# A change to a kernel

A Trainium2 kernel in raw Bass. Each change is traced through the code before it is run; then its result is given, and at the end why.

## The inputs

From the reference program:

~~~python
D_MODEL = 1024
BATCH = 1
SEQ = 1024
DEPTH = 1
DEC_BATCH = 8
DEC_SEQ = 1
PAST_LEN = 256
PAGE_SIZE = 128
POOL_WINDOWS = (2, 4, 8, 16)
POOL_GROUPS = 4
POOL_GROUP = D_MODEL // 8
POOL_WIDTH = POOL_GROUPS * POOL_GROUP
POOL_BUF = max(POOL_WINDOWS) - 1
CHUNK = 128
SG_GROUPS = 4
SG_GROUP = D_MODEL // 8
SG_WIDTH = SG_GROUPS * SG_GROUP
SB_HEADS = 8
SB_HEAD_DIM = D_MODEL // 16
SB_WIDTH = SB_HEADS * SB_HEAD_DIM
SB_BLOCK = 128
SB_SCALE = SB_HEAD_DIM ** -0.5
SB_BIAS_INIT = -5.0
N_BRANCH = 3
BRANCH_WIDTH = 512
IN_SPLITS = (POOL_WIDTH,
             POOL_WIDTH + SG_WIDTH,
             POOL_WIDTH + 2 * SG_WIDTH,
             POOL_WIDTH + 2 * SG_WIDTH + SB_WIDTH,
             POOL_WIDTH + 2 * SG_WIDTH + 2 * SB_WIDTH,
             POOL_WIDTH + 2 * SG_WIDTH + 3 * SB_WIDTH)
IN_WIDTH = IN_SPLITS[-1] + N_BRANCH * D_MODEL
FFN_DIM = ((8 * D_MODEL // 3 + 127) // 128) * 128
CONV_WIDTH = 3
EPS = 1e-6
_drawn_inputs = setup_inputs
def setup_inputs(seed: int = 0) -> dict:
    key = jax.random.key(seed)
    ks = jax.random.split(key, 23)
    n_pages = PAST_LEN // PAGE_SIZE
    n_used = DEC_BATCH * n_pages
    n_pool = n_used + n_used // 4
    def nrm(k, shape, scale):
        return jax.random.normal(k, shape, jnp.float32) * scale
    def gain(k):
        return 1.0 + nrm(k, (DEPTH, D_MODEL), 0.05)
    page_table = jax.random.permutation(ks[5], n_pool)[:n_used].reshape(DEC_BATCH, n_pages).astype(jnp.int32)
    return {
        'x_prompt': nrm(ks[0], (BATCH, SEQ, D_MODEL), 1.0),
        'x_sample': nrm(ks[1], (DEC_BATCH, DEC_SEQ, D_MODEL), 1.0),
        'state_pool': nrm(ks[2], (DEPTH, DEC_BATCH, POOL_BUF, POOL_WIDTH), 1.0),
        'cache_k': nrm(ks[3], (DEPTH, n_pool, PAGE_SIZE, SB_HEADS, SB_HEAD_DIM), 1.0),
        'cache_v': nrm(ks[4], (DEPTH, n_pool, PAGE_SIZE, SB_HEADS, SB_HEAD_DIM), 1.0),
        'page_table': page_table,
        'state_conv': nrm(ks[6], (DEPTH, DEC_BATCH, CONV_WIDTH - 1, 2 * FFN_DIM), 1.0),
        'norm_mix_pre': gain(ks[7]),
        'norm_mix_post': gain(ks[8]),
        'norm_ffn_pre': gain(ks[9]),
        'norm_ffn_post': gain(ks[10]),
        'w_in': nrm(ks[11], (DEPTH, D_MODEL, IN_WIDTH), D_MODEL ** -0.5),
        'pool_w': nrm(ks[12], (DEPTH, POOL_GROUPS, POOL_GROUP, POOL_GROUP), POOL_GROUP ** -0.5),
        'pool_scale': 1.0 + nrm(ks[13], (DEPTH, POOL_WIDTH), 0.05),
        'sg_w': nrm(ks[14], (DEPTH, SG_GROUPS, CHUNK, CHUNK), CHUNK ** -0.5),
        'sg_b': 1.0 + nrm(ks[15], (DEPTH, SG_GROUPS, CHUNK), 0.05),
        'sb_bias': SB_BIAS_INIT + nrm(ks[22], (DEPTH, SB_HEADS), 0.1),
        'w_branch': nrm(ks[16], (DEPTH, N_BRANCH, BRANCH_WIDTH, D_MODEL), BRANCH_WIDTH ** -0.5),
        'w_out': nrm(ks[17], (DEPTH, D_MODEL, D_MODEL), D_MODEL ** -0.5),
        'w_up': nrm(ks[18], (DEPTH, D_MODEL, 2 * FFN_DIM), D_MODEL ** -0.5),
        'conv_w': nrm(ks[19], (DEPTH, CONV_WIDTH, 2 * FFN_DIM), CONV_WIDTH ** -0.5),
        'conv_b': nrm(ks[20], (DEPTH, 2 * FFN_DIM), 0.02),
        'w_down': nrm(ks[21], (DEPTH, FFN_DIM, D_MODEL), FFN_DIM ** -0.5),
    }
def setup_inputs(seed=0):
    import zlib
    import numpy as np
    out = dict(_drawn_inputs(seed))
    spreads = {}
    factors = {'sb_bias': 8.0, 'conv_b': 3.374}
    for name, (base, spread) in spreads.items():
        noise = np.random.default_rng([zlib.crc32(name.encode()), seed]).standard_normal(out[name].shape)
        drawn = base * np.exp(spread * noise) if base else spread * noise
        out[name] = __import__('jax').numpy.asarray(drawn.astype(out[name].dtype))
    for name, factor in factors.items():
        out[name] = (out[name] * factor).astype(out[name].dtype)
    return out
~~~

## The kernel

This version passes the check below. Parts that the changes do not touch are left out, as marked.

~~~python
from contextlib import ExitStack
import concourse.bass as bass
from concourse import mybir
F32 = mybir.dt.float32
F32R = mybir.dt.float32r
BF16 = mybir.dt.bfloat16
I32 = mybir.dt.int32
ALU = mybir.AluOpType
ACT = mybir.ActivationFunctionType
AX_X = mybir.AxisListType.X
P = 128
def build(nc, x_prompt, x_sample, state_pool, cache_k, cache_v, page_table, state_conv,
# ... lines 13 to 17 left out
    TP = x_prompt.shape[1]
    NS = x_sample.shape[0]
    T = TP + NS
    NCH = 3
    CH = T // NCH
    KT = D // P
# ... lines 24 to 33 left out
    FT = F // P
# ... lines 35 to 39 left out
    TAIL = 2 + NS
# ... lines 41 to 54 left out
    U_UP, U_DOWN = [], []
# ... lines 56 to 70 left out
    def freed(stage, par, k):
        return k + (USES[stage][par] + 1)
# ... lines 73 to 95 left out
    with ctx:
        def sb(name, shape, dt=F32, scope=ctx):
            return scope.enter_context(nc.sbuf_tensor(name, shape, dt))
# ... lines 99 to 103 left out
        h_hi = sb("h_hi", [P, KT, T], F32R)
        h_lo = sb("h_lo", [P, KT, T], F32R)
        stage = [sb(f"stage{i}", [P, KT, P]) for i in range(2)]
        w_hi = [sb(f"w_hi{i}", [P, KT, P], F32R) for i in range(2)]
        w_lo = [sb(f"w_lo{i}", [P, KT, P], F32R) for i in range(2)]
        ident = sb("ident", [P, P])
        ones = sb("ones", [P, P])
# ... lines 111 to 114 left out
        NORM_COLS = 3 * KT + SG
        par_t = sb("par_t", [P, NORM_COLS + 4 * 2 * FT])
        g_post, g_ffn, g_fpost = (par_t[:, n * KT:(n + 1) * KT] for n in range(3))
        a_scale = par_t[:, 3 * KT:NORM_COLS]
        conv_par = par_t[:, NORM_COLS:].rearrange("p (j f) -> p j f", j=4)
# ... lines 120 to 125 left out
        tails = sb("tails", [P, 2 * FT, TAIL])
# ... lines 127 to 137 left out
        rstd, ss_acc, sq = (w[:, 0:T] for w in work)
# ... lines 139 to 172 left out
        trunk = sb("trunk", [P, KT, T])
        s_mix = ExitStack()
        y_hi = sb("y_hi", [P, BT, T], F32R, s_mix)
        y_lo = sb("y_lo", [P, BT, T], F32R, s_mix)
        a_raw = sb("a_raw", [P, SG, PAD + T], F32, s_mix)
# ... lines 178 to 186 left out
        spat = sb("spat", [P, SG, T], F32, s_mix)
# ... lines 188 to 194 left out
        vsg_f = [work[2][:, 0:T], sb("vsg_f1", [P, T], F32, s_sg)[:, :]]
        s_sg.close()
        s_gate = ExitStack()
        gate = [sb(f"gate{i}", [P, T], F32, s_gate) for i in range(2)]
        s_gate.close()
        s_mix.close()
# ... lines 201 to 207 stand in the diff
        s_res.close()
        s_ffn = ExitStack()
        GMAX = max(n for _, n in FFN_GROUPS)
        g_hi = sb("g_hi", [P, GMAX, T], F32R, s_ffn)
        g_lo = sb("g_lo", [P, GMAX, T], F32R, s_ffn)
        up = [sb(f"up{i}", [P, T], F32, s_ffn) for i in range(2)]
        conv = [sb(f"conv{i}", [P, T], F32, s_ffn) for i in range(2)]
        s_ffn.close()
        ps_all = [ctx.enter_context(nc.psum_tensor(f"ps{i}", [P, NCH, 512], F32)) for i in range(2)]
        misc_t = ctx.enter_context(nc.psum_tensor("misc", [P, 2 * 512], F32))
        ps = [t[:, :, 0:CH] for t in ps_all]
        ps_flat = [t[:, :, :].rearrange("p a b -> p (a b)") for t in ps_all]
        misc = misc_t[:, :]
        banks = [ps_all[i // NCH][:, i % NCH, :] for i in range(2 * NCH)]
        NZ = 5
        in_ps = [misc, ps_flat[1][:, 0:D]]
# ... lines 224 to 228 left out
        def chunks(ap):
            return ap.rearrange("p (a b) -> p a b", a=NCH)
        def last_cols(par, n):
            return ps_all[par][:, NCH - 1, CH - n:CH]
        cols = [slice(c * CH, (c + 1) * CH) for c in range(NCH)]
        XT_HALF = NT // 2
        XT_GROUPS = [(half, k) for half in range(2) for k in range(KT)] + [(2, 0)]
        M_PARTS = [(u, c) for u in (KT - 4, KT - 3) for c in range(NCH)]
        M_PARTS += [(u, c) for c in range(NCH) for u in (KT - 2, KT - 1)]
        XT_AFTER = [range(min(2 * n, len(XT_GROUPS)), min(2 * n + 2, len(XT_GROUPS))) for n in range(len(M_PARTS))]
        SUMS0 = KT - 1
        SUMS1 = 2 * KT + 2 * (NCH - 1) - 1
        F_PARTS = [(u, c) for c in range(NCH) for u in (KT - 2, KT - 1)]
        ROW_GROUPS = 2 * FT // 4
        ROWS_AFTER = [range(min(2 * n + 1, ROW_GROUPS), min(2 * n + 3, ROW_GROUPS)) for n in range(len(F_PARTS))]
# ... lines 244 to 249 stand in the diff
                                       for w in (w_in, w_out, w_up, w_down))
        wbr_v = w_branch.rearrange("o b (k p) n -> p (o b) k n", p=P)
        sems = {}
        def sem(name):
# ... lines 254 to 257 left out
        ps_free = [sem("ps_free0"), sem("ps_free1")]
# ... lines 259 to 264 left out
        (
            params_in, gpre_in, consts, par_ps, par_sb, ss_made, std_made, rs_made, xn_made, xt_ps,
            h_hi_made, w_hi_made, w_lo_made, unit_done, biasp_made, q_hi_made, kf_made, k_hi_made,
            ktok_ps, ktok_made, vtok_ps, vtok_made, small_ps, small_made, tok_out, z_ready,
            abs_made, e_made, l_ready, spat_biased, q_pads, x1t_ps, x1t_sb, fg_made, spn_ready, hi_ready, sp_ready, sums_made, cum_ready,
            att_ready, pv_done, yc_hi_made, yc_made, pad_zero, own_mask, own_made, dec_o_ps, xg_ps,
            xg_sb, part_ps, msq_made, ssm_ps, ln_made, rm_made, rx_made, x1_even, x1_odd, xsq_made,
            sx_used, fpart_ps, f_summed, fsq_made, ssf_ps, rf_made, y_even, y_odd, stack_in, a_ps,
            a_out, tail_cols, st_in, pt_in, sgw_masked, sg_ps, sg_sb, vsgtok_ps, vsgtok_made,
# ... lines 274 to 280 stand in the diff
            "params_in", "gpre_in", "consts", "par_ps", "par_sb", "ss_made", "std_made", "rs_made",
            "xn_made", "xt_ps", "h_hi_made", "w_hi_made", "w_lo_made", "unit_done", "biasp_made",
            "q_hi_made", "kf_made", "k_hi_made", "ktok_ps", "ktok_made", "vtok_ps", "vtok_made",
            "small_ps", "small_made", "tok_out", "z_ready", "abs_made", "e_made", "l_ready", "spat_biased", "q_pads", "x1t_ps", "x1t_sb", "fg_made",
            "spn_ready", "hi_ready", "sp_ready", "sums_made", "cum_ready", "att_ready", "pv_done",
            "yc_hi_made", "yc_made", "pad_zero", "own_mask", "own_made", "dec_o_ps", "xg_ps",
            "xg_sb", "part_ps", "msq_made", "ssm_ps", "ln_made", "rm_made", "rx_made", "x1_even",
            "x1_odd", "xsq_made", "sx_used", "fpart_ps", "f_summed", "fsq_made", "ssf_ps",
            "rf_made", "y_even", "y_odd", "stack_in", "a_ps", "a_out", "tail_cols", "st_in",
            "pt_in", "sgw_masked", "sg_ps", "sg_sb", "vsgtok_ps", "vsgtok_made", "mixed_ps",
            "spat_made", "kq_made", "zd_made", "zb_made", "dec_abs", "dec_e", "dec_l", "dec_sp",
# ... lines 292 to 298 stand in the diff
                 (pv_done, 2), (tok_out, 16), (yc_made, 1), (small_made, 2), (mix_made, 2), (g_made, 1),
                 (ss_added, 1), (ss_made, 1)]
        TOK_DMAS = 7
# ... lines 302 to 308 left out
        y_banks = [ps_flat[0][:, 0:D], ps_flat[1][:, 0:D], misc]
        yt_buf = {0: y_banks[1], 1: misc, 5: y_banks[0], 6: y_banks[1], 7: misc, 8: y_banks[0],
                  2: y_banks[1], 3: misc, 4: y_banks[0]}
# ... lines 312 to 315 left out
        dec_rows = misc[0:NS * H, 0:HP * P]
        dec_o = misc[:, 512:512 + HP * NS].rearrange("p (a b) -> p a b", a=HP)
        block = ctx.enter_context(nc.Block())
        @block.sync
        def _(sp):
            for s, n in BEGIN:
                sp.sem_inc(s, n)
            def fetch(u, par, src):
                sp.wait_ge(w_lo_made, u + 1)
                sp.dma_start(stage[par][:, 0:src.shape[1], :], src).then_inc(w_landed[par], 16)
# ... lines 326 to 353 left out
            def stack_pair(p):
# ... lines 355 to 357 left out
                sp.wait_ge(ps_free[1], p + freed("att", 1, 1))
# ... lines 359 to 474 left out
        def _(pool):
# ... lines 476 to 511 left out
            with pool.Fori(0, HP) as p:
                for j in range(2):
                    split_hi(j, p * 32 + 32, p * 4 + (2 + j))
                for c, (hh, kb, q0, W, top, last) in enumerate(CHUNKS):
# ... lines 516 to 518 left out
                    nc.gpsimd.tensor_scalar(s_hi[c % 4][:, 0:W], sums[c % 2][:, 0:W], 1.0, 0.0,
                                            ALU.mult, ALU.add).then_inc(hi_ready, 1)
# ... lines 521 to 545 left out
            def window_step(g, m):
# ... lines 547 to 552 left out
                nc.gpsimd.tensor_tensor(win[m % 2][:, PAD:PAD + TP], src[:, PAD:PAD + TP],
                                        src[:, PAD - 2 ** m:PAD + TP - 2 ** m], ALU.add).then_inc(win_step, 1)
            def gate_bias(g):
                pool.wait_ge(spat_made, g + 1)
                rows = spat[:, g, 0:TP].rearrange("p (n t) -> p n t", n=NT)
                nc.gpsimd.tensor_tensor(rows, rows, sgb_all[:, g, :].unsqueeze(1).to_broadcast([P, NT, P]), ALU.add
# ... lines 559 to 561 left out
            for n in range(2 * KT):
                split_hi(n % 2, 16 * (U_MIXC // 2 + 2 + n // 2), U_MIXC + 2 + n)
                for g, m in WINDOWS_AFTER.get(n, []):
                    window_step(g, m)
# ... lines 566 to 571 stand in the diff
                    if c == 0 and k == 0:
# ... lines 573 to 581 stand in the diff
                    pool.wait_ge(yr_made, c * KT + k + 1)
                    if c == 0 and k == 0:
                        pool.wait_ge(x1r_in, 16)
                    nc.gpsimd.tensor_tensor(trunk[:, k, part], trunk[:, k, part], x1_back[:, k, part], ALU.add
                                            ).then_inc(y_even, 1)
            pool.wait_ge(yt_left, 3)
            nc.gpsimd.tensor_tensor(y_s, y_s, x1_s, ALU.add).then_inc(y_even, 1)
        @block.scalar
        def _(act):
# ... lines 591 to 594 left out
            for b in range(len(IN_BATCHES) + 1):
                if b < len(IN_BATCHES):
# ... lines 597 to 604 left out
                    A(std[0:m, n0_:n1_], ss[0:m, n0_:n1_], ACT.Sqrt, bias=eps[0:m, :], scale=1.0 / D
                      ).then_inc(std_made, 1)
                for n in (IN_BATCHES[b - 1] if b > 0 else []):
                    m = P if n < NT else NS
                    act.wait_ge(xt_ps, n + 1)
                    A(h_hi[:, :, n * P:n * P + m],
                      in_ps[n % 2][:, 0:KT * m].rearrange("p (k t) -> p k t", k=KT), ACT.Copy).then_inc(h_hi_made, 1)
            act.wait_ge(par_ps, 1)
            A(par_t[:, :], misc[:, 0:PAR_COLS], ACT.Copy).then_inc(par_sb, 1)
            A(conv_st[:, 0:ST0, :, :].rearrange("p f b j -> p (f b j)"),
              misc[:, ST_AT:ST_AT + ST0 * 2 * NS], ACT.Copy).then_inc(par_sb, 1)
            A(conv_st[:, ST0:, :, :].rearrange("p f b j -> p (f b j)"),
              misc[:, 512:512 + (2 * FT - ST0) * 2 * NS], ACT.Copy).then_inc(par_sb, 1)
            act.preload_act_table_set("natural_log_exp_and_others")
            with act.Fori(0, HP) as p:
                act.wait_ge(unit_done, p * 4 + 1)
                A(q_dec[:, :], last_cols(0, NS), ACT.Copy, scale=SCALE)
                for hh, r in enumerate(HEAD_ROWS):
                    A(chunks(q_st[hh][r, :]), ps[0][r], ACT.Copy, scale=SCALE).then_inc(q_hi_made, 1)
                act.wait_ge(unit_done, p * 4 + 2)
                A(chunks(k_f[:, :]), ps[1], ACT.Copy).then_inc(kf_made, 1)
                for hh, r in enumerate(HEAD_ROWS):
                    A(chunks(k_st[hh][r, :]), ps[1][r], ACT.Copy).then_inc(k_hi_made, 1)
                act.wait_ge(unit_done, p * 4 + 3)
                A(chunks(v_f[:, :]), ps[0], ACT.Copy).then_inc(ps_free[0], 1)
                act.wait_ge(biasp_made, p * 2 + 2)
                def soft_abs(c):
# ... lines 632 to 635 left out
                    A(zl[c % 4][:, 0:W], z_bank[c][:, 0:W], ACT.Abs, bias=bias_p[:, hh:hh + 1]).then_inc(abs_made, 1)
                def soft_exp(c):
                    t = zl[c % 4][:, 0:CHUNKS[c][3]]
                    act.wait_ge(abs_made, p * NCK + (c + 1))
                    A(t, t, ACT.Exp, scale=-1.0).then_inc(e_made, 1)
                def soft_ln(c):
                    t = zl[c % 4][:, 0:CHUNKS[c][3]]
                    act.wait_ge(e_made, p * NCK + (c + 1))
                    A(t, t, ACT.Ln, bias=ones[:, 0:1]).then_inc(l_ready, 1)
# ... lines 645 to 673 left out
            def vsg_out(g):
                par = g % 2
# ... lines 676 to 681 left out
                A(spat[:, g, TP:T], last_cols(par, NS), ACT.Identity, bias=b0[:, g:g + 1],
                  scale=w00[:, g:g + 1]).then_inc(ps_free[par], 1)
# ... lines 684 to 707 left out
            A(sgv_tok[:, :], banks[4][0:NS, 0:SG * P], ACT.Copy).then_inc(sgv_sb, 1)
            mix_out(3)
            act.wait_ge(dec_o_ps, 1)
            A(y_hi[:, :, TP:T], dec_o, ACT.Copy).then_inc(ydec_hi, 1)
            act.preload_act_table_set("sigmoid_and_others")
            def gates(name, first, adds):
                with act.Fori(0, KT // 2) as i:
                    for k in range(2):
                        act.wait_ge(unit_done, i * 4 + (first + 2 * k + 1))
                        if adds is None:
                            act.wait_ge(ps_free[1], i * 2 + freed(name, 1, k - 1))
                        else:
                            act.wait_ge(mix_made, i * 2 + (adds + k + 1))
                        A(chunks(gate[k][:, :]), ps[0], ACT.Sigmoid).then_inc(ps_free[0], 1)
            gates("mixc", U_MIXC, None)
            for g in range(SG):
                act.wait_ge(ya_ps, g + 1)
                A(chunks(y_hi[:, g, :]), ps[g % 2], ACT.Copy, scale=a_scale[:, g:g + 1]).then_inc(y_hi_made, 1)
            gates("mixa", U_MIXA, 0)
            with act.Fori(0, SG // 2) as i:
                for k in range(2):
                    act.wait_ge(ps_free[k], i + freed("u", k, 1))
# ... lines 730 to 732 left out
            act.wait_ge(unit_done, U_OUT - 1)
            with act.Fori(0, KT) as k:
                act.wait_ge(mix_made, k + (2 + KT + 1))
                A(h_hi[:, bass.ds(k, 1), :], trunk[:, bass.ds(k, 1), :], ACT.Copy).then_inc(mhi_made, 1)
            act.preload_act_table_set("natural_log_exp_and_others")
            act.wait_ge(m_split, KT)
            act.dma_start(xr_tok[:, 0:NT, :], x_prompt.rearrange("o (n q) d -> q (o n) d", q=P)).then_inc(xr_in, 16)
            act.dma_start(xr_tok[0:NS, NT, :], x_sample.rearrange("b t d -> (b t) d")).then_inc(xr_in, 16)
            def m_out(i, k):
                t = bass.ds(i * 2 + k, 1)
                act.wait_ge(unit_done, i * 2 + (U_OUT + k + 1))
                A(trunk[:, t, :].rearrange("p o (a b) -> p (o a) b", a=NCH), ps[k], ACT.Copy, scale=g_post[:, t])
                act.wait_ge(ss_added, i * 2 + (k + 1))
                A(chunks(sq), ps[k], ACT.Square).then_inc(ps_free[k], 1)
            def x_out(first, end):
                for n in range(first, min(end, len(XT_GROUPS))):
                    half, k = XT_GROUPS[n]
                    src = misc[:, (n % 2) * 512:(n % 2 + 1) * 512]
                    act.wait_ge(xg_ps, n + 1)
                    if half < 2:
                        A(x_t[:, k, half * 512:(half + 1) * 512], src, ACT.Copy).then_inc(xg_sb, 1)
                    else:
                        A(x_t[:, :, TP:T], src[:, 0:KT * NS].rearrange("p (k b) -> p k b", k=KT), ACT.Copy
                          ).then_inc(xg_sb, 1)
            def m_part_out(n):
                u, c = M_PARTS[6 + n]
                if c < NCH - 1:
                    act.wait_ge(part_ps, n + 1)
                else:
                    act.wait_ge(unit_done, U_OUT + u + 1)
                A(trunk[:, u, cols[c]], ps[u % 2][:, c, :], ACT.Copy, scale=g_post[:, u:u + 1])
                if n >= 3:
                    act.wait_ge(ss_added, SUMS0 + (n - 2))
                A(m_sq[n % 3][:, :], ps[u % 2][:, c, :], ACT.Square).then_inc(msq_made, 1)
            def rstd_of(c, made, step, psum):
# ... lines 768 to 793 stand in the diff
            x_out(0, 6)
            m_out(KT // 2 - 2, 0)
            x_out(6, 10)
            x_out(10, 12)
            m_out(KT // 2 - 2, 1)
            m_part_out(0)
            x_out(12, 14)
            m_part_out(1)
            x_out(14, 16)
# ... lines 803 to 836 stand in the diff
                    A(g_hi[:, bass.ds(j, 1), :].rearrange("p o t -> p (o t)"), conv[0][:, :], ACT.Copy
                      ).then_inc(g_hi_made, 1)
                if g == 0:
                    act.wait_ge(x1_out, 16)
                    with act.Fori(0, KT // 2) as i:
                        for k in range(2):
                            act.wait_ge(unit_done, i * 2 + (U_DOWN[g] + k + 1))
                            A(trunk[:, bass.ds(i * 2 + k, 1), :].rearrange("p o (a b) -> p (o a) b", a=NCH),
                              ps[k], ACT.Copy).then_inc(ps_free[k], 1)
            act.preload_act_table_set("natural_log_exp_and_others")
            def late_gain(k):
                if k < KT - 2:
                    act.wait_ge(sq_made, k + 1)
                else:
                    act.wait_ge(fsq_made, len(F_PARTS) - KT + k + 1)
                A(trunk[:, k, late], trunk[:, k, late], ACT.Copy, scale=g_fpost[:, k:k + 1]).then_inc(fg_made, 1)
            def x1_tokens_out(g):
# ... lines 854 to 857 left out
                A(dst, misc[0:m, half * 512:(half + 1) * 512], ACT.Copy).then_inc(x1t_sb, 1)
            for n in range(KT - 2):
                i, k = divmod(n, 2)
                act.wait_ge(ps_free[k], i + freed(LAST_DOWN, k, 1))
                act.wait_ge(ss_added, n + (SUMS0 + 6))
                A(sq, trunk[:, n, :], ACT.Square).then_inc(sq_made, 1)
# ... lines 864 to 874 left out
            def f_square(n):
                u, c = F_PARTS[n]
                act.wait_ge(f_summed, n + 1)
                if n >= 3:
                    act.wait_ge(ss_added, SUMS1 + (n - 2))
                A(m_sq[n % 3][:, :], trunk[:, u, cols[c]], ACT.Square).then_inc(fsq_made, 1)
# ... lines 881 to 883 left out
            def y_out(n):
                act.wait_ge(yt_ps, Y_ORDER.index(n) + 1)
                if n >= 4:
                    act.wait_ge(y_out_done[n % 4], 16 * (n // 4))
                A(y_tok[:, n % 4, :], yt_buf[n], ACT.Copy).then_inc(yt_left, 1)
# ... lines 889 to 918 left out
        def _(dve):
            V = nc.vector
            def split_lo(par, u):
                dve.wait_ge(w_hi_made, u + 1)
                V.tensor_tensor(w_lo[par][:, :, :], stage[par][:, :, :], w_hi[par][:, :, :].bitcast(F32),
                                ALU.subtract).then_inc(w_lo_made, 1)
# ... lines 925 to 1073 left out
            def pooled(g):
# ... lines 1075 to 1077 left out
                V.tensor_tensor(edge[:, 0:w - 1], s[:, 0:w - 1], inv_cnt[:, 0:w - 1], ALU.mult).then_inc(pool_edge, 1)
                dve.wait_ge(pool_edge, 2 * g + 1)
                V.tensor_tensor(edge[:, 0:w - 1], edge[:, 0:w - 1], a[:, 0:w - 1], ALU.subtract).then_inc(pool_edge, 1)
                dve.wait_ge(pool_edge, 2 * g + 2)
                V.scalar_tensor_tensor(a, s, 1.0 / w, a, ALU.mult, ALU.subtract).then_inc(pool_d, 1)
# ... lines 1083 to 1086 left out
                V.tensor_reduce(pre[:, :], pool_st[:, g, :].rearrange("p (b j) -> p b j", b=NS)[:, :, PB - (w - 1):PB],
                                AX_X, ALU.add).then_inc(pool_pre, 1)
                dve.wait_ge(pool_pre, 2 * g + 1)
                V.tensor_tensor(pre[:, :], pre[:, :], ad, ALU.add).then_inc(pool_pre, 1)
                dve.wait_ge(pool_pre, 2 * g + 2)
                V.scalar_tensor_tensor(ad, pre[:, :], 1.0 / w, ad, ALU.mult, ALU.subtract).then_inc(pool_d, 1)
# ... lines 1093 to 1097 left out
            for g in range(SG):
                dve.wait_ge(y_hi_made, g + 1)
                V.scalar_tensor_tensor(chunks(y_lo[:, g, :]), ps[g % 2], a_scale[:, g:g + 1],
                                       chunks(y_hi[:, g, :]).bitcast(F32), ALU.mult, ALU.subtract
                                       ).then_inc(ps_free[g % 2], 1)
            mix("mixa", U_MIXA, 0)
            dve.wait_ge(spat_biased, SG)
            with dve.Fori(0, SG // 2) as i:
                for k in range(2):
                    g = bass.ds(i * 2 + k, 1)
                    sv = spat[:, g, :].rearrange("p o (a b) -> p (o a) b", a=NCH)
                    dve.wait_ge(unit_done, i * 2 + (U_U + k + 1))
                    V.tensor_tensor(sv, ps[k], sv, ALU.mult).then_inc(ps_free[k], 1)
                    split_lo(k, i * 2 + (U_U + k + 2))
                    dve.wait_ge(y_hi_made, i * 2 + (SG + k + 1))
                    V.tensor_tensor(y_lo[:, g, :], spat[:, g, :], y_hi[:, g, :].bitcast(F32), ALU.subtract
# ... lines 1114 to 1122 left out
            with dve.Fori(0, KT // 2 - 1) as i:
                for k in range(2):
                    split_lo(k, i * 2 + (U_OUT + k + 2))
                    dve.wait_ge(ps_free[k], i + freed("out", k, 1))
                    dve.wait_ge(ss_added, i * 2 + (k + 1))
                    V.tensor_tensor(ss_acc, ss_acc, sq, ALU.add).then_inc(ss_added, 1)
            def add_part_squares(c):
                for n in (2 * c, 2 * c + 1):
                    dve.wait_ge(msq_made, n + 1)
# ... lines 1132 to 1173 stand in the diff
                with dve.Fori(0, size) as j:
                    for k in range(2):
# ... lines 1176 to 1183 stand in the diff
                                               conv_par[:, 1, f], c[:, TP:T], ALU.mult, ALU.add).then_inc(conv_step, 1)
                        dve.wait_ge(conv_step, s0 + 1)
                        V.scalar_tensor_tensor(c[:, 2:TP], x[:, 0:TP - 2], conv_par[:, 0, f], c[:, 2:TP],
                                               ALU.mult, ALU.add).then_inc(conv_step, 1)
                        dve.wait_ge(conv_step, s0 + 2)
                        V.scalar_tensor_tensor(c[:, TP:T], conv_st[:, f, :, 0].rearrange("p o b -> p (o b)"),
                                               conv_par[:, 0, f], c[:, TP:T], ALU.mult, ALU.add).then_inc(conv_step, 1)
                    dve.wait_ge(gelu_made, j + (f0 + 1))
                    dve.wait_ge(conv_step, j * 8 + (8 * f0 + 8))
                    V.tensor_tensor(conv[0][:, :], conv[0][:, :], conv[1][:, :], ALU.mult).then_inc(gv_made, 1)
                    dve.wait_ge(g_hi_made, j + (f0 + 1))
                    V.tensor_tensor(g_lo[:, bass.ds(j, 1), :].rearrange("p o t -> p (o t)"), conv[0][:, :],
                                    g_hi[:, bass.ds(j, 1), :].rearrange("p o t -> p (o t)").bitcast(F32),
                                    ALU.subtract).then_inc(g_made, 1)
                name = f"down{g}"
                if g > 0:
                    for k in range(2):
                        dve.wait_ge(ps_free[k], freed(f"down{g - 1}", k, KT // 2))
# ... lines 1202 to 1204 left out
                with dve.Fori(0, KT // 2 - last_group) as i:
                    for k in range(2):
                        if g > 0:
                            t = trunk[:, bass.ds(i * 2 + k, 1), :].rearrange("p o (a b) -> p (o a) b", a=NCH)
                            dve.wait_ge(unit_done, i * 2 + (U_DOWN[g] + k + 1))
                            V.tensor_tensor(t, ps[k], t, ALU.add).then_inc(ps_free[k], 1)
                        split_lo(k, i * 2 + (U_DOWN[g] + k + 2))
                        if last_group:
                            dve.wait_ge(sq_made, i * 2 + (k + 1))
                            dve.wait_ge(ss_added, i * 2 + (SUMS0 + 6 + k))
                            V.tensor_tensor(ss_acc, ss_acc, sq, ALU.add).then_inc(ss_added, 1)
            def sum_part(n):
# ... lines 1217 to 1219 left out
                else:
                    dve.wait_ge(unit_done, U_DOWN[-1] + u + 1)
                V.tensor_tensor(trunk[:, u, cols[c]], ps[u % 2][:, c, :], trunk[:, u, cols[c]], ALU.add
                                ).then_inc(f_summed, 1)
            def add_f_square(n):
                c = F_PARTS[n][1]
                dve.wait_ge(fsq_made, n + 1)
                dve.wait_ge(ss_added, SUMS1 + n)
                V.tensor_tensor(ss_acc[:, cols[c]], ss_acc[:, cols[c]], m_sq[n % 3][:, :], ALU.add
                                ).then_inc(ss_added, 1)
            def last_residual(c, first, end):
# ... lines 1231 to 1233 left out
                for k in range(first, end):
                    V.scalar_tensor_tensor(trunk[:, k, part], trunk[:, k, part], g_fpost[:, k:k + 1],
                                           rstd[:, part], ALU.mult, ALU.mult).then_inc(yr_made, 1)
# ... lines 1237 to 1240 left out
            def late_tokens(n):
# ... lines 1242 to 1244 left out
                dve.wait_ge(yt_ps, Y_ORDER.index(n) + 1)
# ... lines 1246 to 1270 left out
        def _(pe):
            M = nc.tensor.matmul
# ... lines 1273 to 1287 left out
            def column_products(out, par, c, xs, first, count):
                n = 3 * len(xs)
                for i in range(first, first + count):
                    x_hi, x_lo = xs[i // 3]
                    w, x = ((w_lo, x_hi), (w_hi, x_lo), (w_hi, x_hi))[i % 3]
                    t = M(out, w[par][:, i // 3, :], x[:, c * CH:(c + 1) * CH], start=(i == 0), stop=(i == n - 1),
                          skip_group_check=True)
                return t
            hs = [(h_hi[:, k, :], h_lo[:, k, :]) for k in range(KT)]
            ys = [(y_hi[:, k, :], y_lo[:, k, :]) for k in range(BT)]
            pe.wait_ge(consts, NCONST + 5)
            FIRST_Q = {4: (0, 0, KT), 5: (0, KT, KT), 6: (0, 2 * KT, KT),
                       7: (1, 0, 3 * KT // 2), 8: (1, 3 * KT // 2, 3 * KT // 2)}
            for n in range(NT + 1):
# ... lines 1302 to 1308 left out
                if n in FIRST_Q:
                    c, first, count = FIRST_Q[n]
# ... lines 1311 to 1328 left out
            with pe.Fori(0, HP) as p:
# ... lines 1330 to 1333 left out
                def scores(c):
                    hh, kb, q0, W, top, last = CHUNKS[c]
                    z = z_bank[c][:, 0:W]
                    M(z, k_st[hh][:, kb * P:(kb + 1) * P], q_lo[hh][:, q0:q0 + W], start=True, stop=False,
                      skip_group_check=True)
                    t = M(z, k_st[hh][:, kb * P:(kb + 1) * P], q_st[hh][:, q0:q0 + W], start=False, stop=True,
                          skip_group_check=True)
# ... lines 1341 to 1343 left out
                def softplus_sums(c):
# ... lines 1345 to 1349 left out
                    if not top:
                        Wb = CHUNKS[c - 1][3]
                        M(z[:, W - Wb:W], neg_rest[:, :], s_lo[(c - 1) % 4][:, 0:Wb], start=False, stop=False,
                          skip_group_check=True)
                        t = M(z[:, W - Wb:W], neg_rest[:, :], s_hi[(c - 1) % 4][:, 0:Wb], start=False, stop=True,
                              skip_group_check=True)
                    t.then_inc(cum_ready, 1)
                def values(c):
# ... lines 1358 to 1362 left out
                    M(misc[:, q0:q0 + W], v_tok[:, kb, :], att[c % 2][:, 0:W], start=top, stop=last,
                      skip_group_check=True).then_inc(pv_done, 1)
# ... lines 1365 to 1465 left out
            M(dec_sums[:, 0:half], neg_tri[:, :].bitcast(F32), sp_d[:, half:], start=False, stop=False,
              skip_group_check=True)
            M(dec_sums[:, 0:half], neg_rest[:, :].bitcast(F32), sp_d[:, half:], start=False, stop=True,
              skip_group_check=True).then_inc(dec_cum, 1)
# ... lines 1470 to 1495 left out
            for g in range(SG):
                pe.wait_ge(pool_d, 3 * SG)
                pe.wait_ge(ps_free[g % 2], freed("pool", g % 2, g // 2))
# ... lines 1499 to 1502 left out
            branch("mixa", U_MIXA, lambda: [pe.wait_ge(ps_free[k], freed("mixa", k, 0)) for k in range(2)])
            with pe.Fori(0, SG // 2) as i:
                for k in range(2):
                    unit(i * 2 + (U_U + k), k, i + freed("u", k, 0), hs)
            branch("mixb", U_MIXB, lambda: pe.wait_ge(yb_made, SG))
            first_three = [(k, par) for par in range(2) for k in range(3)]
            last_two = [(k, par) for par in range(2) for k in (KT - 2, KT - 1)]
            for k, par in first_three + [(k, par) for k in range(3, KT - 2) for par in range(2)] + last_two:
                if k == 0:
                    pe.wait_ge(w_lo_made, U_OUT + par + 3)
                    pe.wait_ge(ps_free[par], freed("out", par, 0))
                pe.wait_ge(m_split, k + 1)
                x_hi, x_lo = hs[k]
                for n, (w, x) in enumerate(((w_lo, x_hi), (w_hi, x_lo), (w_hi, x_hi))):
                    for c in range(NCH):
                        t = M(ps[par][:, c, :], w[par][:, k, :], x[:, cols[c]], start=(k == 0 and n == 0),
                              stop=(k == KT - 1 and n == 2), skip_group_check=True)
                if k == KT - 1:
                    t.then_inc(unit_done, 1)
            with pe.Fori(1, KT // 2 - 2) as i:
                for k in range(2):
                    unit(i * 2 + (U_OUT + k), k, i + freed("out", k, 0), hs)
            def mean_squares(c):
                pe.wait_ge(ss_added, SUMS0 + 2 * (c + 1))
# ... lines 1527 to 1535 stand in the diff
                if n in (0, NCH):
                    pe.wait_ge(w_lo_made, U_OUT + u + 3)
                    pe.wait_ge(ps_free[u % 2], freed("out", u % 2, KT // 2 - 2))
                if n in (2 * NCH, 2 * NCH + 1):
                    pe.wait_ge(w_lo_made, U_OUT + u + 3)
# ... lines 1541 to 1547 stand in the diff
                    t.then_inc(unit_done, 1)
                elif n >= 2 * NCH:
                    t.then_inc(part_ps, 1)
                for g in XT_AFTER[n]:
                    half, k = XT_GROUPS[g]
                    dst = misc[:, (g % 2) * 512:(g % 2 + 1) * 512]
                    if g >= 2:
                        pe.wait_ge(xg_sb, g - 1)
                    if half < 2:
                        for j in range(XT_HALF):
                            t = T_(dst[:, j * P:(j + 1) * P], xr_tok[:, half * XT_HALF + j, k * P:(k + 1) * P])
                    else:
                        for k in range(KT):
                            t = T_(dst[:, k * NS:(k + 1) * NS], xr_tok[0:NS, NT, k * P:(k + 1) * P])
# ... lines 1562 to 1584 stand in the diff
                        unit(j * 2 + (U_UP[g] + k), k, j + freed(f"up{g}", k, 0), hs)
                gs = [(g_hi[:, k, :], g_lo[:, k, :]) for k in range(size)]
                if g == len(FFN_GROUPS) - 1:
                    continue
                with pe.Fori(0, KT // 2) as i:
                    for k in range(2):
                        unit(i * 2 + (U_DOWN[g] + k), k, i + freed(f"down{g}", k, 0), gs,
                             (lambda kt: pe.wait_ge(g_made, f0 + kt + 2)) if k == 0 else None)
            def f_mean_squares(c):
                pe.wait_ge(ss_added, SUMS1 + 2 * (c + 1))
                M(ps[0][:, c, :], ones[:, :], ss_acc[:, cols[c]], start=True, stop=True, skip_group_check=True
                  ).then_inc(ssf_ps, 1)
            def tail_rows(r):
                if r >= 2:
                    pe.wait_ge(tail_sb, r - 1)
                for j in range(4):
                    t = T_(misc[0:TAIL, (r % 2) * 512 + j * P:(r % 2) * 512 + (j + 1) * P], tails[:, 4 * r + j, :])
# ... lines 1602 to 1627 left out
            for n, (u, c) in enumerate(F_PARTS):
                if n < 2:
                    pe.wait_ge(w_lo_made, U_DOWN[-1] + u + 3)
                    pe.wait_ge(ps_free[u % 2], freed(LAST_DOWN, u % 2, KT // 2 - 1))
# ... lines 1632 to 1640 left out
                t.then_inc(fpart_ps if c < NCH - 1 else unit_done, 1)
# ... lines 1642 to 1657 left out
            for j, n in enumerate(range(Y_WHOLE, NT + 1)):
                m = P if n < NT else NS
                t = M(ss_tok[0:m, j:j + 1], ss_acc[:, n * P:n * P + m], ones[:, 0:1], start=True, stop=True,
                      skip_group_check=True)
# ... lines 1662 to 1699 left out
~~~

## The check

Each version is built for the chip and then run in the instruction-level simulator with its race detector on. The run must end, and the outputs must be finite and agree with the reference within bounds. A version can fail by a data race, a semaphore race, a deadlock, NaN or inf, wrong values, a read of memory that it has not written, or a refusal by the build. The simulator fills memory that was never written with NaN and refuses most reads of bytes that still belong to an earlier tile.

## Change 1, to the kernel above

~~~diff
--- before.py
+++ after.py
@@ -201,7 +201,6 @@
         s_res = ExitStack()
         xr_tok = sb("xr_tok", [P, NT + 1, D], F32, s_res)
         x_t = sb("x_t", [P, KT, T], F32, s_res)
-        hn = [sb(f"hn{i}", [P, CH], F32, s_res) for i in range(3)]
         x_sq = [sb(f"x_sq{i}", [P, CH], F32, s_res)[:, :] for i in range(3)]
         x_sq += [work[2][:, i * CH:(i + 1) * CH] for i in range(NCH)]
         m_sq = [sb(f"m_sq{i}", [P, CH], F32, s_res) for i in range(3)]
@@ -244,6 +243,7 @@
         X1_GROUPS = [(n, half) for n in range(Y_WHOLE, NT + 1) for half in range(2)]
         res_cols = [cols[0], slice(CH, Y_WHOLE * P)]
         late = slice(Y_WHOLE * P, T)
+        sx_bank = [misc[:, i * 512:i * 512 + CH] for i in range(2)]
         x1_dram = nc.dram_tensor("x1_scratch", [P, KT, T], F32, kind="Internal").ap()
         q_dram = nc.dram_tensor("q_scratch", [NS, HP * P], F32, kind="Internal").ap()
         win_v, wout_v, wup_v, wdn_v = (w.rearrange("o (k p) n -> p (o k) n", p=P)
@@ -274,7 +274,7 @@
             mixed_ps, spat_made, kq_made, zd_made, zb_made, dec_abs, dec_e, dec_l, dec_sp, dec_cum,
             dec_arg, dec_att, dec_pv, ydec_hi, ydec_made, sgv_ps, sgv_sb, pads_made, win_step,
             pool_edge, pool_pre, pool_d, ya_ps, y_hi_made, mix_made, yb_made, mhi_made, m_split,
-            sq_made, ss_added, xr_in, mr_made, hn_made, hn_hi, h2_made, x1_out, conv_step,
+            sq_made, ss_added, xr_in, mr_made, sq_paired, hn_hi, h2_made, up_scaled, x1_out, conv_step,
             gelu_made, gv_made, g_hi_made, g_made, tail_ps, tail_sb, x1r_in, yr_made, yt_ps,
             yt_left, y_new, hi_begun, out_done, ss_zero
         ) = (sem(n) for n in (
@@ -292,7 +292,7 @@
             "dec_cum", "dec_arg", "dec_att", "dec_pv", "ydec_hi", "ydec_made", "sgv_ps", "sgv_sb",
             "pads_made", "win_step", "pool_edge", "pool_pre", "pool_d", "ya_ps", "y_hi_made",
             "mix_made", "yb_made", "mhi_made", "m_split", "sq_made", "ss_added", "xr_in", "mr_made",
-            "hn_made", "hn_hi", "h2_made", "x1_out", "conv_step", "gelu_made", "gv_made",
+            "sq_paired", "hn_hi", "h2_made", "up_scaled", "x1_out", "conv_step", "gelu_made", "gv_made",
             "g_hi_made", "g_made", "tail_ps", "tail_sb", "x1r_in", "yr_made", "yt_ps", "yt_left",
             "y_new", "hi_begun", "out_done", "ss_zero"))
         BEGIN = [(ps_free[0], 1), (ps_free[1], 1), (w_lo_made, 2), (sp_ready, 3), (cum_ready, 3),
@@ -566,6 +566,10 @@
                 if 11 <= n < 11 + SG:
                     gate_bias(n - 11)
             split_stage(U_MIXA, U_UP[0] - 2 - U_MIXA)
+            def pair_squares(n):
+                a, b = (x_sq[(2 * n + i) % len(x_sq)] for i in range(2))
+                pool.wait_ge(xsq_made, 2 * n + 2)
+                nc.gpsimd.tensor_tensor(a, a, b, ALU.add).then_inc(sq_paired, 1)
             for c in range(NCH):
                 for k in range(0, KT, 2):
                     pool.wait_ge(mr_made, c * KT + k + 1)
@@ -573,9 +577,14 @@
                         pool.wait_ge(xg_sb, len(XT_GROUPS))
                     nc.gpsimd.tensor_tensor(trunk[:, k, cols[c]], trunk[:, k, cols[c]], x_t[:, k, cols[c]], ALU.add
                                             ).then_inc(x1_even, 1)
+                    if k > 0 or c > 1:
+                        pair_squares(c * (KT // 2) + k // 2 - 1)
                 if c == 0:
                     for j in range(2):
                         split_hi(j, 16 * (U_UP[0] // 2 + 1), U_UP[0] + j)
+                        if j == 0:
+                            pair_squares(KT // 2 - 1)
+            pair_squares(NCH * KT // 2 - 1)
             split_stage(U_UP[0], U_END - 2 - U_UP[0])
             for c, part in enumerate(res_cols):
                 for k in range(0, KT, 2):
@@ -768,26 +777,23 @@
                 A(rstd[:, cols[c]], psum, ACT.Ln, bias=eps[:, :], scale=1.0 / D).then_inc(ln_made, 1)
                 act.wait_ge(ln_made, step)
                 A(rstd[:, cols[c]], rstd[:, cols[c]], ACT.Exp, scale=-0.5).then_inc(made, 1)
-            LN_ORDER = [("m", 0), ("x1", 0), ("m", 1), ("m", 2), ("x1", 1), ("x1", 2)]
+            LN_ORDER = [("m", 0), ("m", 1), ("m", 2), ("x1", 0), ("x1", 1), ("x1", 2)]
             def rstd_m(c):
                 act.wait_ge(ssm_ps, c + 1)
                 rstd_of(c, rm_made, LN_ORDER.index(("m", c)) + 1, ps[0][:, c, :])
             def rstd_x(c):
-                act.wait_ge(sx_used, (c + 1) * KT)
-                rstd_of(c, rx_made, LN_ORDER.index(("x1", c)) + 1, ps[1][:, c, :])
-            def x1_squares(c, first, end):
+                act.wait_ge(sx_used, (c + 1) * KT // 2)
+                rstd_of(c, rx_made, LN_ORDER.index(("x1", c)) + 1, sx_bank[c % 2])
+            def x1_use(c, first, end):
                 for k in range(first, end):
                     j = c * KT + k
                     act.wait_ge(x1_odd if k % 2 else x1_even, c * (KT // 2) + k // 2 + 1)
+                    A(h_hi[:, k, cols[c]], trunk[:, k, cols[c]], ACT.Copy, scale=g_ffn[:, k:k + 1]).then_inc(hn_hi, 1)
                     if j >= len(x_sq):
-                        act.wait_ge(sx_used, j + 1 - len(x_sq))
+                        act.wait_ge(sx_used, (j - len(x_sq)) // 2 + 1)
                     else:
                         act.wait_ge(ss_added, SUMS0)
                     A(x_sq[j % len(x_sq)], trunk[:, k, cols[c]], ACT.Square).then_inc(xsq_made, 1)
-            def h_out(c):
-                for k in range(KT):
-                    act.wait_ge(hn_made, c * KT + k + 1)
-                    A(h_hi[:, k, cols[c]], hn[(c * KT + k) % 3][:, :], ACT.Copy).then_inc(hn_hi, 1)
             with act.Fori(0, KT // 2 - 2) as i:
                 for k in range(2):
                     m_out(i, k)
@@ -803,34 +809,32 @@
             m_part_out(2)
             x_out(16, 18)
             rstd_m(0)
-            x1_squares(0, 0, KT // 2)
+            x1_use(0, 0, 2)
             m_part_out(3)
-            x1_squares(0, KT // 2, KT)
+            x1_use(0, 2, 5)
+            m_part_out(4)
+            x1_use(0, 5, 7)
+            rstd_m(1)
+            x1_use(0, 7, KT)
+            m_part_out(5)
+            rstd_m(2)
+            x1_use(1, 0, 5)
             rstd_x(0)
-            rstd_m(1)
-            m_part_out(4)
-            h_out(0)
-            m_part_out(5)
-            x1_squares(1, 0, len(x_sq))
-            rstd_m(2)
-            x1_squares(1, len(x_sq), KT)
-            x1_squares(2, 0, len(x_sq) - 1)
+            x1_use(1, 5, KT)
+            x1_use(2, 0, 5)
             rstd_x(1)
-            x1_squares(2, len(x_sq) - 1, KT)
-            h_out(1)
+            x1_use(2, 5, KT)
             rstd_x(2)
-            h_out(2)
             for g, (f0, size) in enumerate(FFN_GROUPS):
                 act.preload_act_table_set("gelu_apprx_tanh_and_others")
                 with act.Fori(0, size) as j:
                     act.wait_ge(g_made, j + (f0 + 1))
                     for k in range(2):
                         f = bass.ds(j + (f0 + k * FT), 1)
-                        act.wait_ge(unit_done, j * 2 + (U_UP[g] + k + 1))
-                        A(chunks(up[k][:, :]), ps[k], ACT.Copy)
-                        A(tails[:, f, :].rearrange("p o t -> p (o t)"), last_cols(k, TAIL), ACT.Copy)
-                        A(chunks(conv[k][:, :]), ps[k], ACT.Identity, bias=conv_par[:, 3, f],
-                          scale=conv_par[:, 2, f]).then_inc(ps_free[k], 1)
+                        act.wait_ge(ps_free[k], j + freed(f"up{g}", k, 1))
+                        A(tails[:, f, :].rearrange("p o t -> p (o t)"), up[k][:, T - TAIL:T], ACT.Copy)
+                        A(conv[k][:, :], up[k][:, :], ACT.Identity, bias=conv_par[:, 3, f],
+                          scale=conv_par[:, 2, f]).then_inc(up_scaled, 1)
                     act.wait_ge(conv_step, j * 8 + (8 * f0 + 4))
                     A(conv[0][:, :], conv[0][:, :], ACT.Gelu_apprx_tanh).then_inc(gelu_made, 1)
                     act.wait_ge(gv_made, j + (f0 + 1))
@@ -1132,42 +1136,32 @@
                     dve.wait_ge(ss_added, SUMS0 + n)
                     V.tensor_tensor(ss_acc[:, cols[c]], ss_acc[:, cols[c]], m_sq[n % 3][:, :], ALU.add
                                     ).then_inc(ss_added, 1)
-            def residual(c):
+            def ffn_input(c):
                 dve.wait_ge(rm_made, c + 1)
-                for k in range(KT):
-                    V.tensor_tensor(trunk[:, k, cols[c]], trunk[:, k, cols[c]], rstd[:, cols[c]], ALU.mult
-                                    ).then_inc(mr_made, 1)
-                    if c == 0 and k == 1:
-                        dve.wait_ge(xg_sb, len(XT_GROUPS))
-                    if k % 2:
-                        dve.wait_ge(mr_made, c * KT + k + 1)
-                        V.tensor_tensor(trunk[:, k, cols[c]], trunk[:, k, cols[c]], x_t[:, k, cols[c]], ALU.add
-                                        ).then_inc(x1_odd, 1)
-            def ffn_h(c):
-                dve.wait_ge(rx_made, c + 1)
-                for k in range(KT + 1):
-                    j = c * KT + k
-                    if c == 0 and k == KT // 2:
-                        split_lo(1, U_UP[0] + 1)
+                for k in range(KT + 2):
                     if k < KT:
-                        if j >= 3:
-                            dve.wait_ge(h2_made, j - 2)
-                        V.scalar_tensor_tensor(hn[j % 3][:, :], trunk[:, k, cols[c]], g_ffn[:, k:k + 1],
-                                               rstd[:, cols[c]], ALU.mult, ALU.mult).then_inc(hn_made, 1)
-                    if k > 0:
-                        dve.wait_ge(hn_hi, j)
-                        V.tensor_tensor(h_lo[:, k - 1, cols[c]], hn[(j - 1) % 3][:, :],
-                                        h_hi[:, k - 1, cols[c]].bitcast(F32), ALU.subtract).then_inc(h2_made, 1)
+                        V.tensor_tensor(trunk[:, k, cols[c]], trunk[:, k, cols[c]], rstd[:, cols[c]], ALU.mult
+                                        ).then_inc(mr_made, 1)
+                        if c == 0 and k == 1:
+                            dve.wait_ge(xg_sb, len(XT_GROUPS))
+                        if k % 2:
+                            dve.wait_ge(mr_made, c * KT + k + 1)
+                            V.tensor_tensor(trunk[:, k, cols[c]], trunk[:, k, cols[c]], x_t[:, k, cols[c]], ALU.add
+                                            ).then_inc(x1_odd, 1)
+                    if k > 1:
+                        dve.wait_ge(hn_hi, c * KT + k - 1)
+                        V.scalar_tensor_tensor(h_lo[:, k - 2, cols[c]], trunk[:, k - 2, cols[c]], g_ffn[:, k - 2:k - 1],
+                                               h_hi[:, k - 2, cols[c]].bitcast(F32), ALU.mult, ALU.subtract
+                                               ).then_inc(h2_made, 1)
+                    if c == 0 and k == 5:
+                        add_part_squares(1)
             add_part_squares(0)
-            residual(0)
-            add_part_squares(1)
+            ffn_input(0)
             split_lo(0, U_UP[0])
-            ffn_h(0)
             add_part_squares(2)
-            residual(1)
-            residual(2)
-            ffn_h(1)
-            ffn_h(2)
+            split_lo(1, U_UP[0] + 1)
+            ffn_input(1)
+            ffn_input(2)
             dve.wait_ge(ssm_ps, NCH)
             V.memset(ss_acc, 0.0).then_inc(ss_zero, 1)
             for g, (f0, size) in enumerate(FFN_GROUPS):
@@ -1176,8 +1170,11 @@
                         f = bass.ds(j + (f0 + k * FT), 1)
                         c, x = conv[k], up[k]
                         s0 = j * 8 + (8 * f0 + 4 * k)
+                        dve.wait_ge(unit_done, j * 2 + (U_UP[g] + k + 1))
+                        dve.wait_ge(rx_made, NCH)
+                        V.tensor_tensor(chunks(x[:, :]), ps[k], chunks(rstd), ALU.mult).then_inc(ps_free[k], 1)
                         split_lo(k, j * 2 + (U_UP[g] + k + 2))
-                        dve.wait_ge(ps_free[k], j + freed(f"up{g}", k, 1))
+                        dve.wait_ge(up_scaled, j * 2 + (2 * f0 + k + 1))
                         V.scalar_tensor_tensor(c[:, 1:TP], x[:, 0:TP - 1], conv_par[:, 1, f], c[:, 1:TP],
                                                ALU.mult, ALU.add).then_inc(conv_step, 1)
                         V.scalar_tensor_tensor(c[:, TP:T], conv_st[:, f, :, 1].rearrange("p o b -> p (o b)"),
@@ -1527,9 +1524,10 @@
                 M(ps[0][:, c, :], ones[:, :], ss_acc[:, cols[c]], start=True, stop=True, skip_group_check=True
                   ).then_inc(ssm_ps, 1)
             def x1_square_sums(c):
-                for k in range(KT):
-                    pe.wait_ge(xsq_made, c * KT + k + 1)
-                    M(ps[1][:, c, :], ones[:, :], x_sq[(c * KT + k) % len(x_sq)], start=(k == 0), stop=(k == KT - 1),
+                for n in range(KT // 2):
+                    i = c * (KT // 2) + n
+                    pe.wait_ge(sq_paired, i + 1)
+                    M(sx_bank[c % 2], ones[:, :], x_sq[2 * i % len(x_sq)], start=(n == 0), stop=(n == KT // 2 - 1),
                       skip_group_check=True).then_inc(sx_used, 1)
             pe.wait_ge(xr_in, 32)
             for n, (u, c) in enumerate(M_PARTS):
@@ -1541,7 +1539,6 @@
                     pe.wait_ge(ps_free[u % 2], freed("out", u % 2, KT // 2 - 1))
                 t = column_products(ps[u % 2][:, c, :], u % 2, c, hs, 0, 3 * KT // 2)
                 if n == len(M_PARTS) - 1:
-                    x1_square_sums(0)
                     mean_squares(1)
                 t = column_products(ps[u % 2][:, c, :], u % 2, c, hs, 3 * KT // 2, 3 * KT // 2)
                 if c == NCH - 1:
@@ -1562,23 +1559,34 @@
                     t.then_inc(xg_ps, 1)
                 if n == 2 * NCH + 2:
                     mean_squares(0)
-            pe.wait_ge(w_lo_made, U_UP[0] + 4)
-            for c in range(NCH):
-                order = [(k, par) for k in range(KT) for par in range(2)]
-                if c == NCH - 1:
-                    order = [(k, par) for par in range(2) for k in range(KT)]
-                for k, par in order:
-                    pe.wait_ge(h2_made, c * KT + k + 1)
-                    x_hi, x_lo = hs[k]
-                    for n, (w, x) in enumerate(((w_lo, x_hi), (w_hi, x_lo), (w_hi, x_hi))):
-                        t = M(ps[par][:, c, :], w[par][:, k, :], x[:, cols[c]], start=(k == 0 and n == 0),
-                              stop=(k == KT - 1 and n == 2), skip_group_check=True)
-                    if c == NCH - 1 and k == KT - 1:
-                        t.then_inc(unit_done, 1)
-                if c == 0:
+            def up_products(c, k, par):
+                pe.wait_ge(h2_made, c * KT + k + 1)
+                x_hi, x_lo = hs[k]
+                for n, (w, x) in enumerate(((w_lo, x_hi), (w_hi, x_lo), (w_hi, x_hi))):
+                    t = M(ps[par][:, c, :], w[par][:, k, :], x[:, cols[c]], start=(k == 0 and n == 0),
+                          stop=(k == KT - 1 and n == 2), skip_group_check=True)
+                if c == NCH - 1 and k == KT - 1:
+                    t.then_inc(unit_done, 1)
+            for par in range(2):
+                pe.wait_ge(w_lo_made, U_UP[0] + par + 3)
+                for k in range(KT):
+                    up_products(0, k, par)
+                if par == 0:
                     mean_squares(2)
-                    x1_square_sums(1)
-                    x1_square_sums(2)
+            x1_square_sums(0)
+            for k in range(KT):
+                for par in range(2):
+                    up_products(1, k, par)
+            x1_square_sums(1)
+            for k in range(5):
+                for par in range(2):
+                    up_products(2, k, par)
+            pe.wait_ge(rx_made, 1)
+            for k in range(5, KT):
+                up_products(2, k, 0)
+            x1_square_sums(2)
+            for k in range(5, KT):
+                up_products(2, k, 1)
             for g, (f0, size) in enumerate(FFN_GROUPS):
                 with pe.Fori(1 if g == 0 else 0, size) as j:
                     for k in range(2):
~~~

### Trace

**Step 1. Hunks in order.**
- SBUF: `hn` (3 buffers of [P, CH]) is removed. `x_sq` and `m_sq` stay.
- `sx_bank`: two views of `misc`, columns 0:344 and 512:856, one per PSUM bank.
- Semaphores: `hn_made` is replaced by `sq_paired`, and `up_scaled` is added, in both lists.
- Pool: `pair_squares(n)` adds `x_sq[2n+1]` into `x_sq[2n]` (mod 6) after `xsq_made`, and increments `sq_paired`.
- Scalar: `LN_ORDER` is reordered. `rstd_x` waits on half as many `sx_used` and reads `sx_bank`. `x1_use` writes `h_hi` and `x_sq`, and its `sx_used` threshold changes. The call sequence is rewritten. The up stage reads `up[k]`.
- Vector: `ffn_input` merges the residual with `h_lo`. The up stage scales PSUM by `rstd` and releases `ps_free`.
- Tensor: `x1_square_sums` takes pairs. The call inside the last M part is removed, and the first up products are reordered around three sum calls.

**Step 2. Sizes.** T = 1024 + 8 = 1032, CH = 344, KT = 8. `x_sq` has 3 own buffers plus 3 slices of `work[2]`, so `len(x_sq)` is 6. A 344-column fp32 output is 1376 bytes and fits one bank. Removing `hn` only shrinks SBUF.

**Step 3. Does `sx_bank` overwrite transposes that are still being read?** The X transposes use both halves of `misc`. Pool waits `xg_sb >= len(XT_GROUPS)` = 17 before its first add with `x_t`. A square reaches the PE through `x1_even`, `xsq_made` and `sq_paired`, so the sums start after those evacuations. For c = 2 bank 0 is used again, and `pe.wait_ge(rx_made, 1)` precedes `x1_square_sums(2)`. That covers the read in `rstd_x(0)`. The reuse of `misc` is ordered here.

**Step 4. Pair indices.** Pair n uses `x_sq[2n % 6]` and the following slot, and waits `xsq_made >= 2n + 2`.
- Pair 0: slots 0 and 1, `xsq_made` 2.
- Pair 3: slots 0 and 1 again, `xsq_made` 8.
- Pair 11: slots 4 and 5, `xsq_made` 24.

Pool order for c = 0 gives pairs 0, 1, 2 inside the k loop at k = 2, 4, 6 (`k > 0`), at index k/2 - 1. Pair 3 follows the first `split_hi`. For c = 1, k = 0 is skipped, and k = 2, 4, 6 give 4, 5, 6. For c = 2, k = 0 gives pair 7, then 8, 9, 10, and the last call gives 11. All twelve are present. The operands are SBUF only, which Pool may use.

**Step 5. Who increments `sx_used`, and when?** The only printed increment is in `x1_square_sums`: `M(sx_bank[c % 2], ...).then_inc(sx_used, 1)`. `BEGIN`, whose entries are all printed, does not list it. Before the change, `x1_square_sums(0)` stood in the middle of the last M part. Now its first call follows this loop:

`for par in range(2): pe.wait_ge(w_lo_made, ...); for k in range(KT): up_products(0, k, par)`

So all 16 calls of `up_products(0, ...)` come before the first `sx_used` increment on the PE queue. The k = 7 call waits `h2_made >= 0*8 + 7 + 1` = 8.

**Step 6. What produces `h2_made` 8?** In `ffn_input(0)`, trip k handles `h_lo[k-2]` after `dve.wait_ge(hn_hi, k - 1)`.
- k = 2: waits `hn_hi` 1, gives `h2_made` 1.
- k = 5: waits 4, gives 4, then runs `add_part_squares(1)`.
- k = 8: waits 7, gives 7.
- k = 9: waits 8, gives 8.

So `h2_made` 8 needs `hn_hi` 8.

**Step 7. What produces `hn_hi` 8?** `x1_use` increments it once per k, just before that k's square. The Scalar calls run as follows.
- `x1_use(0, 0, 2)`: `hn_hi` 1, 2; squares j = 0, 1 wait `ss_added >= SUMS0` = 7.
- `m_part_out(3)`: needs `part_ps` 4 and `ss_added` SUMS0 + 1, both supplied (part 9, `add_part_squares(0)`).
- `x1_use(0, 2, 5)`: `hn_hi` 3, 4, 5.
- `m_part_out(4)`: waits unit 6's `unit_done`, incremented at part 10, before the PE blocks in part 11.
- `x1_use(0, 5, 7)`: k = 5 gives `hn_hi` 6 and its square. k = 6 gives `hn_hi` 7, then j = 6 satisfies `j >= len(x_sq)`, so `act.wait_ge(sx_used, (6 - 6) // 2 + 1)` waits for 1.
- `rstd_m(1)`, then `x1_use(0, 7, KT)`, the only producer of `hn_hi` 8, come after that wait.

**Step 8. Does the PE reach the sums some other way?** For part 11, `mean_squares(1)` waits `ss_added >= 7 + 4` = 11. That needs `msq_made` 4 and DVE at k = 5, which needs `hn_hi` 4. Both are available, so the PE passes. `w_lo_made` for `U_UP[0]` comes from the two `split_lo` calls. `split_lo(0, ...)` is issued only after `ffn_input(0)` ends, and thus also needs `hn_hi` 8.

The product wait is therefore `pe.wait_ge(w_lo_made, U_UP[0] + 3)`, where `BEGIN` contributes 2 to that count. Stage `U_UP[0]` needs `split_lo(0, U_UP[0])`, itself behind `ffn_input(0)`. This corrects step 5's picture: the PE already stops at that first wait, ahead of k = 0 and not only at k = 7. The cycle is the same, and neither wait lets `x1_square_sums(0)` run.

**Step 9. The cycle.** Scalar holds at `sx_used >= 1` (j = 6). The PE must pass the `U_UP[0]` weights and `h2_made` 8 before producing it. Vector needs `hn_hi` 8 for both. Scalar gives `hn_hi` 8 only after its hold. Could Pool help? It supplies `sq_paired` 1, but only the PE turns that into `sx_used`. Scalar's queue is strict FIFO, so k = 7 cannot pass the wait. Nothing timing-dependent enters.

**Step 10. Remaining places.** In the up stage Scalar waits `ps_free`, now incremented by Vector after its write of `up[k]`. Vector waits `up_scaled`, `2*f0 + 2*j + k + 1`, before touching `conv[k]`. The counts match: 2 per j. The Vector product has one PSUM operand and one in SBUF (`rstd`), which is legal. `LN_ORDER` m0, m1, m2, x0, x1, x2 agrees with the calls `rstd_m(0)`, `rstd_m(1)`, `rstd_m(2)`, `rstd_x(0)`, `rstd_x(1)`, `rstd_x(2)`.

**Step 11. Weighing.** No build refusal and no earlier unordered access was found. The circular wait between the j = 6 square, `h2_made` and `w_lo_made`, and the moved `x1_square_sums(0)` is met on every schedule. The forecast is that the run stops with Scalar, Tensor and Vector waiting on each other.

Verdict before the run: it deadlocks (chance of passing: 3 in 100).

### Result

The version deadlocked.

~~~text
DeadlockException: Deadlock detected!
simulate(): machine quiescent with 20 timeline(s) still parked — deadlock:
  core 0 I-1540: parked on SemWait { wait: SyncWait { sync_type: semaphore, id: 183, ant_name: Some("xsq_made"), wait_mode: sem_ge_imm, wait_value: Some(8), wait_reg: None }, receive_overhead_ns: 35 }
  core 0 I-2364: parked on SemWait { wait: SyncWait { sync_type: semaphore, id: 184, ant_name: Some("sx_used"), wait_mode: sem_ge_imm, wait_value: Some(1), wait_reg: None }, receive_overhead_ns: 8 }
[cut]
~~~

## Trying a fix

Step 9 found this cycle: Scalar's `sx_used` 1 is step 7's wait for j = 6; Pool's `xsq_made` 8 is pair 3, starved behind it. The message is cut. Waits for 5 (j = 14) and 9 (j = 22) repeat the slip; eight `x_sq` buffers cure all three.

~~~diff
--- before.py
+++ after.py
@@ -202,5 +202,5 @@
         xr_tok = sb("xr_tok", [P, NT + 1, D], F32, s_res)
         x_t = sb("x_t", [P, KT, T], F32, s_res)
-        x_sq = [sb(f"x_sq{i}", [P, CH], F32, s_res)[:, :] for i in range(3)]
+        x_sq = [sb(f"x_sq{i}", [P, CH], F32, s_res)[:, :] for i in range(5)]
         x_sq += [work[2][:, i * CH:(i + 1) * CH] for i in range(NCH)]
         m_sq = [sb(f"m_sq{i}", [P, CH], F32, s_res) for i in range(3)]
~~~

With length 8, chunk 0 needs no `sx_used`, chunk 1 needs at most 4 and chunk 2 at most 8, all supplied by the sums of the preceding chunk. Pairs stay aligned because 8 is even. Two added buffers take less than the three removed `hn` buffers. The remaining risk is a second fault hidden until now, likely in the rewritten up stage or a left-out wait on `tails`. Chance of passing: 77 in 100.

The patched version passed the check.

The pass bears out the `sx_used` cycle and the length of eight for all three chunks; it was not run on a chip. The patch cures the fault and adds no order: it drops the `sx_used` waits of j = 6 and 7, and lowers each later threshold by one. It gives back the space of two of the three removed `hn` buffers, 2752 bytes per partition. The forecast's risk about `tails` was a guess at left-out lines. No further place to mend shows in the printed code.

## Why change 1 failed

The rule is that a wait cannot be met when its only increment lies behind work that needs what the waiting engine issues later. It comes from the code. The Trainium skill's hang-debugging page lists an unsatisfiable set of semaphore waits as a cause of kernel hangs, so a chip would hang too (not run).

Before the change, `x1_square_sums(0)` stood inside the last M part, ahead of any up product, so its slots were released there.

The trace in hindsight. Step 7 decided it, by running Scalar's calls to j = 6, and steps 5, 6 and 8 closed the cycle. The trace stopped at chunk 0; the same count applies to chunks 1 and 2, where `up_products(1, 7, par)` and `up_products(2, 7, 0)` stand ahead of the sums that release the slots. The result confirms the Scalar wait, and the pass confirms that more buffers break the cycle. Which PE wait held is not shown; step 8's `w_lo_made` follows from the printed lines. The patched version leaves the checks of `sx_bank` in step 3 and of the up stage in step 10 without an objection from the simulator; it settles nothing about the chip.

To carry over. When a consumer that frees ring buffers is moved behind other work, and its producer is interleaved with what that work needs, count how many items the producer must issue before the first release, and compare that with the ring length: here seven squares, j = 0 to 6, come ahead of `hn_hi` 8, and Pool's pair 3, which stands ahead of `split_hi(1, ...)` and waits `xsq_made` 8, needs j = 7 too, so eight against six buffers. Repeat the count for each later chunk.
